# A change to a kernel

A Trainium2 kernel in raw Bass. Each change is traced through the code before it is run; then its result is given, and at the end why.

## The inputs

From the reference program:

~~~python
D_MODEL = 1024
BATCH = 1
SEQ = 1024
DEPTH = 1
DEC_BATCH = 1
DEC_SEQ = 64
PAST_LEN = 2048
CHUNK = 64
Q_BLOCK = 128
A_HEADS = 8
NOPE_DIM = 64
ROPE_DIM = 32
V_DIM = 64
Q_LORA = 384
KV_LORA = 256
ROPE_THETA = 10000.0
SM_SCALE = (NOPE_DIM + ROPE_DIM) ** -0.5
R_HEADS = 8
R_HEAD_DIM = 64
R_WIDTH = R_HEADS * R_HEAD_DIM
DECAY_LORA = 64
AAA_LORA = 64
GATE_LORA = 128
RW_COLS = 3 * R_WIDTH + DECAY_LORA + AAA_LORA + GATE_LORA
MLA_COLS = Q_LORA + KV_LORA + ROPE_DIM
IN_COLS = MLA_COLS + RW_COLS
D_MIX = A_HEADS * V_DIM + R_WIDTH
D_FF = -(-8 * D_MODEL // (3 * 256)) * 256
RMS_EPS = 1e-6
LNX_EPS = 64e-5
kernel_name = 'hybrid_mla_rwkv7_stream_step'
~~~

The reference program's inputs, by name, type and shape:

~~~text
x_prompt: float32 [1, 1024, 1024]
x_sample: float32 [1, 64, 1024]
c_prompt: float32 [1, 1024]
c_sample: float32 [1, 1024]
cache_ckv: float32 [1, 1, 2048, 256]
cache_krope: float32 [1, 1, 2048, 32]
state_wkv: float32 [1, 1, 8, 64, 64]
state_shift: float32 [1, 1, 1792]
ada_w: float32 [1, 1024, 6144]
ada_b: float32 [1, 6144]
norm_g: float32 [1, 4, 1024]
w_in: float32 [1, 1024, 2464]
q_norm_g: float32 [1, 384]
kv_norm_g: float32 [1, 256]
w_uq: float32 [1, 384, 768]
w_uk: float32 [1, 256, 8, 64]
w_uv: float32 [1, 256, 8, 64]
rw_mu: float32 [1, 1792]
rw_w0: float32 [1, 512]
rw_w2: float32 [1, 64, 512]
rw_a0: float32 [1, 512]
rw_a2: float32 [1, 64, 512]
rw_g2: float32 [1, 128, 512]
rw_kk: float32 [1, 512]
rw_ka: float32 [1, 512]
rw_rk: float32 [1, 8, 64]
lnx_g: float32 [1, 512]
lnx_b: float32 [1, 512]
w_out: float32 [1, 1024, 1024]
w_gate: float32 [1, 1024, 2816]
w_up: float32 [1, 1024, 2816]
w_down: float32 [1, 2816, 1024]
~~~

## The kernel

This version passes the check below. Parts that the changes do not touch are left out, as marked.

~~~python
import itertools
from contextlib import ExitStack, contextmanager
import numpy as np
import concourse.bass as bass
from concourse import mybir
F32 = mybir.dt.float32
F32R = mybir.dt.float32r
ALU = mybir.AluOpType
ACT = mybir.ActivationFunctionType
AX_X = mybir.AxisListType.X
P = 128
D = 1024
KD = D // P
TP = 1024
TS = 64
T = TP + TS
PAST = 2048
C = 64
HEADS = 8
PAIRS = HEADS // 2
# ... lines 21 to 23 left out
KQ, KKV = QL // P, KVL // P
RW = 512
KR = RW // P
# ... lines 27 to 30 left out
TM = T + 1
SAMPLE_COL = TP + 1
# ... lines 33 to 38 left out
LEVELS = 6
SF = 6
CHUNKS = TP // C
# ... lines 42 to 48 left out
K_CHUNKS = CH + [(T + 512 * j, 512) for j in range(PAST // 512)]
V_GROUPS = [[0, 1, 2, 3], [4, 5, 6, 7], [8]] + [list(range(9 + 4 * j, 13 + 4 * j)) for j in range(4)]
PROMPT_JOBS = list(reversed(range(TP // C)))
SAMPLE_JOB, SAMPLE_PARTS, SAMPLE_AT = TP // C, 4, 6
SKEYS = TS + PAST
SPART = SKEYS // SAMPLE_PARTS
JOB_ORDER = PROMPT_JOBS[:SAMPLE_AT] + [SAMPLE_JOB] + PROMPT_JOBS[SAMPLE_AT:]
JOBS = len(JOB_ORDER)
def job_groups(job):
    n, most = (job // 2 + 1, 4) if job < SAMPLE_JOB else (1 + PAST // P, 3)
    parts = -(-n // most)
    return [(n * i // parts, n * (i + 1) // parts) for i in range(parts)]
TURNS = [(job, t0, t1) for job in JOB_ORDER for t0, t1 in job_groups(job)]
T_END = {job: i + 1 for i, (job, _, _) in enumerate(TURNS)}
SCORES = [(job, 0) for job in PROMPT_JOBS[:2]]
# ... lines 64 to 71 stand in the diff
assert all(sorted(x) == list(range(min(x), max(x) + 1)) for x in OUT_BLOCKS)
def pair_units(first, last):
    units = [("keys", l, 0) for l in range(len(K_CHUNKS)) if first]
    units += [("query", l, 0) for l in range(2 * len(CH))] + [("value", g, 0) for g in range(len(V_GROUPS))]
    next_keys = [("keys", l, 1) for l in range(len(K_CHUNKS)) if not last]
    scored, out, before = 0, None, None
    blocks = OUT_BLOCKS
    def scores(count):
        nonlocal scored
        new = range(scored, min(scored + count, N_SCORES))
        scored += len(new)
        units.extend(("scores", x, 0) for x in new)
# ... lines 84 to 90 stand in the diff
            units.append(("turn", x, 0))
            if out is not None:
# ... lines 93 to 100 stand in the diff
            if before is not None:
                units.append(("values", before, 0))
                if TURNS[before][0] != job and any(TURNS[before][0] == x[-1] for x in blocks):
                    out = TURNS[before][0]
            before = x
    return units + [("values", before, 0), ("out", JOB_ORDER[-1], 0)] + next_keys
FIRST_UNITS, MID_UNITS, LAST_UNITS = pair_units(True, False), pair_units(False, False), pair_units(False, True)
def unit_counts(units):
    return [int(kind not in ("exp", "norm", "out")) for kind, _, _ in units]
SLOTS = TP // C + 2
SLOT_UNITS, LAST_SLOT_UNITS = 2 + 1 + 2 * (LEVELS - 1), 4
EARLY, LATE = 4, 32
LATE_SPLITS = [3] * 4 + [2] * 10
WB = 6
class Steps:
    def __init__(self, eng, sem):
        self.eng, self.sem, self.base, self.n = eng, sem, 0, 0
# ... lines 118 to 122 left out
    def done(self, ins):
        self.mark(ins)
        self.wait()
    @contextmanager
    def loop(self, count, per):
        start = self.base + self.n
        count = count if isinstance(count, range) else range(count)
        with self.eng.Fori(count[0], count[-1] + 1) as i:
            self.base, self.n = (i * per + (start - count[0] * per) if per else start), 0
            yield i
            assert self.n == per, f"the body makes {self.n} steps, not {per}"
        self.base, self.n = start + len(count) * per, 0
def build(nc, d):
    with ExitStack() as ctx:
        def sem(name):
            return ctx.enter_context(nc.semaphore(name))
        def place(start, *tensors):
            out = []
            for name, shape, *dt in tensors:
                out.append(nc.alloc_sbuf_tensor_at(name, shape, dt[0] if dt else F32, offset=start))
                start += -(-int(np.prod(shape[1:])) * 4 // 32) * 32
            return *out, start
        (con, vec, mod, gains, cs_c, omm, oma, sh_out, sm, krope, rstd, WA) = place(
# ... lines 146 to 149 left out
            ("sh_out", [P, 14, 2]), ("sm", [P, 32]),
            ("krope", [P, T]), ("rstd", [P, T]))
        tile = [P, KD, P]
        wraw0, wraw1, whi0, whi1, wlo0, wlo1, R1 = place(
            WA, ("wraw0", tile), ("wraw1", tile), ("whi0", tile, F32R), ("whi1", tile, F32R), ("wlo0", tile, F32R), ("wlo1", tile, F32R))
        wraw, whi, wlo = [wraw0, wraw1], [whi0, whi1], [wlo0, wlo1]
        hhi, hlo, R2 = place(R1, ("hhi", [P, KD, T], F32R), ("hlo", [P, KD, T], F32R))
        END = nc.sbuf_usable_end
        sq = [P, 4, 364]
        x1, s0, s1, r0, r1, end = place(R2, ("x1", [P, KD, T]), ("sq1_0", sq), ("sq1_1", sq), ("mrow0", [P, P]), ("mrow1", [P, P]))
        sq1, mrow = [s0, s1], [r0, r1]
        assert end <= END
        *slab, end = place(R1, *((f"slab{u}", [P, KD, 512]) for u in range(EARLY)))
        assert end <= R2
        cq, ckv, raw0, raw1, mix, end = place(R2, ("cq", [P, KQ, T]), ("ckv", [P, KKV, T]), ("raw0", [P, TM + 1]), ("raw1", [P, TM + 1]),
                                              ("mix", [P, RW_TILES, TM]))
        raw = [raw0, raw1]
        assert end <= END
        cr0, l0, l1, ends = place(-(-(end - 5 * TM * 4) // 32) * 32, ("cond0", [P, D]), ("late0", [P, D]), ("late1", [P, D]))
        assert ends <= end - 2 * TM * 4
        cr1, end = place(end, ("cond1", [P, D]))
        assert end <= END
        cond, late = [cr0, cr1], [l0, l1]
        RAW_AT = R2 + (KQ + KKV) * T * 4
        MIX_AT = RAW_AT + 2 * (-(-(TM + 1) * 4 // 32) * 32)
        lw, kk, bb, sqr, rn, w2a2, g2, end = place(R1, ("lw", [P, KR, TM]), ("kk", [P, KR, TM]), ("bb", [P, KR, TM]), ("sqr", [P, TM]),
                                                   ("rn", [P, TM]), ("w2a2", [P, RW]), ("g2", [P, RW]))
        assert end <= R2
        sl0, sl1, end = place(WA, ("sq_lat0", sq), ("sq_lat1", sq))
        sq_lat = [sl0, sl1]
        bn0, bn1, go0, go1, tmp, end = place(WA, ("bn0", [P, TM]), ("bn1", [P, TM]), ("go0", [P, TM]), ("go1", [P, TM]), ("tmp", [P, TM]))
        bonus, gout = [bn0, bn1], [go0, go1]
        assert end <= R1
        cum, pinc0, pneg, bk, ar0, vv, gm0, tt0, xt, bktm0, uv, st0, st1, rhs, end = place(
            WA, ("cum", [P, PAIRS, C + 1]), ("pinc0", [P, PAIRS, C + 1]), ("pneg", [P, PAIRS, C]), ("bk", [P, PAIRS, 2 * C]),
            ("ar0", [P, PAIRS, 2 * C]), ("vv", [P, PAIRS, 2, C]), ("gm0", [P, 2, PAIRS, 2 * C]),
            ("tt0", [P, 2, PAIRS, C]),
            ("xt", [P, PAIRS, C]), ("bktm0", [P, PAIRS, P]), ("uv", [P, PAIRS, P]), ("st0", [P, PAIRS, DH]), ("st1", [P, PAIRS, DH]),
            ("rhs", [P, PAIRS, C]))
        state = [st0, st1]
        assert end <= R1
        gm1, end = place(WA - T * 4, ("gm1", [P, 2, PAIRS, 2 * C]))
        assert end <= WA
        nlev, tt1, end = place(RAW_AT, ("nlev", [P, LEVELS, PAIRS, C]), ("tt1", [P, 2, PAIRS, C]))
        assert end <= MIX_AT
        past, kt0, kt1, qt0, qt1, vt, aw, pinc1, end = place(
            R1, ("past", [P, KKV, PAST]), ("kt0", [P, KEYS]), ("kt1", [P, KEYS]), ("qt0", [P, T]), ("qt1", [P, T]), ("vt", [P, 25, P]), ("aw", [P, 1280]),
# ... lines 197 to 206 stand in the diff
        assert end <= OATT_AT
        oatt, _ = place(OATT_AT, ("oatt", [P, PAIRS, T]))
        yt, _ = place(R2, ("yt", [P, KR, T]))
        bon, gat, end = place(MIX_AT, ("bon", [P, KR, T]), ("gat", [P, KR, T]))
        assert end <= OATT_AT
        yn, ysq0, ysq1, end = place(R1, ("yn", [P, KR, T]), ("ysq0", [P, T]), ("ysq1", [P, T]))
        ysq = [ysq0, ysq1]
        assert end <= R2
        m1, x2, s0, s1, end = place(R2, ("m1", [P, KD, T]), ("x2", [P, KD, T]), ("sq2_0", sq), ("sq2_1", sq))
        sq2 = [s0, s1]
        assert end <= END
        acc, ahi, alo, draw, dhi0, dhi1, dlo0, dlo1, sil0, sil1, sil2, end = place(
            R2, ("acc", [P, KD, T]), ("ahi", [P, 4, T], F32R), ("alo", [P, 4, T], F32R), ("draw", [P, D]),
# ... lines 220 to 222 left out
        assert end <= END
        x3, _ = place(R1, ("x3", [P, KD, T]))
        s0, s1, end = place(R1 + KD * T * 4, ("sq3_0", sq), ("sq3_1", sq))
        assert end <= R2
        sq3 = [s0, s1]
        ps = ctx.enter_context(nc.psum_tensor("ps", [P, 8, 512], F32))
        ident = con[:, K_IDENT:K_IDENT + P]
        ones = con[:, K_ONES:K_ONES + P]
        block64 = con[:, K_BLOCK:K_BLOCK + P]
        gmask = con[:, K_GMASK:K_GMASK + P]
        eye2 = con[:, K_EYE2:K_EYE2 + C]
# ... lines 234 to 266 left out
        c_cum, c_exp_a, c_exp, c_ab, c_k, c_v = sem("c_cum"), sem("c_exp_a"), sem("c_exp"), sem("c_ab"), sem("c_k"), sem("c_v")
        c_gmm, c_tr, c_gm, c_tm, c_lev = sem("c_gmm"), sem("c_tr"), sem("c_gm"), sem("c_tm"), sem("c_lev")
        c_xmm, c_xev, c_tmm, c_tev = sem("c_xmm"), sem("c_xev"), sem("c_tmm"), sem("c_tev")
        c_rmm, c_rev, c_umm, c_uev, c_ymm, c_yev, c_smm, c_sev = (sem(n) for n in (
            "c_rmm", "c_rev", "c_umm", "c_uev", "c_ymm", "c_yev", "c_smm", "c_sev"))
        c_uvv = sem("c_uvv")
        state_out = sem("state_out")
        mean_mm, yc_done, ysq_done, var_mm, y_root, y_norm, y_affine = (sem(n) for n in (
            "mean_mm", "yc_done", "ysq_done", "var_mm", "y_root", "y_norm", "y_affine"))
        rw_done = sem("rw_done")
        qkv_norm = sem("qkv_norm")
        past_in, aw_in = sem("past_in"), sem("aw_in")
        krope_put = sem("krope_put")
# ... lines 280 to 286 stand in the diff
        x2_in, x2_done, x2_out = sem("x2_in"), sem("x2_done"), sem("x2_out")
        acc_zero = sem("acc_zero")
        d_in, d_hi, d_lo, down_ready = sem("d_loaded"), sem("d_hi"), sem("d_lo"), sem("down_ready")
        d_added = sem("down_added")
        sil_ready, act_hi, act_lo, prod_ready = sem("silu_ready"), sem("act_hi"), sem("act_lo"), sem("product_ready")
        krope_copied = sem("krope_copied")
        x3_in, scaled, y_done, stored = sem("x3_in"), sem("scaled"), sem("y_done"), sem("stored")
        def start_at_one(eng, *sems):
            for x in sems:
                eng.sem_inc(x, 1)
        OUT_M = (MLA_TILES + RW_TILES) // 2
        FF_M = OUT_M + KD // 2
        END_M = FF_M + 2 * GROUPS
        def segments(c):
            a, n = CH[c]
            b = a + n
            return [(a, n, 0)] if b <= TP else [(a, TP - a, 0), (TP, b - TP, 1)]
        def o_parts(h):
            return [(h[:, 0:KR, :], oatt[:, :, :]), (h[:, KR:KD, :], yt[:, :, :])]
# ... lines 306 to 331 left out
        for r, (name, (k, _)) in enumerate(NORMS.items()):
# ... lines 333 to 345 left out
        def norm_sum(pe, name, sqbuf, c):
# ... lines 347 to 352 left out
            for j in range(per):
                piece = first_piece[name] + c * per + j
                pe.wait_ge(sq_ready, piece + 1)
                for i in range(4 * j, min(4 * j + 4, k)):
                    mm = nc.tensor.matmul(ps[:, 6 + q % 2, 0:n], ones, sqbuf[piece % 2][:, i - 4 * j, 0:n], start=(i == 0), stop=(i == k - 1))
# ... lines 358 to 368 left out
        def norm_recip(dve, name, c):
# ... lines 370 to 372 left out
            nc.vector.reciprocal(rstd[:, a:a + n], rstd[:, a:a + n]).then_inc(rstd_ready, 1)
            dve.wait_ge(rstd_ready, q + 1)
        def probs_of(job):
            return spr if job == SAMPLE_JOB else probs[PROMPT_JOBS.index(job) % 2]
        def tile_rows(job, t):
            if job == SAMPLE_JOB:
                return 8 + t, TS + P * (t - 1) if t else 0, P if t else TS
            return t, P * t, min(P, C * (job + 1) - P * t)
        def score_pieces(x):
            job, part = SCORES[x]
            at, n, step_n = (TP + SPART * part, SPART, SPART // 2) if job == SAMPLE_JOB else (0, C * (job + 1), 512)
            return [(b, at + s, min(step_n, n - s)) for b, s in enumerate(range(0, n, step_n))]
        def score_cols(x):
            job, _ = SCORES[x]
            banks = ps[:, 2 * (x % 2):2 * (x % 2) + 2, :]
            return banks[:, :, 0:SPART // 2] if job == SAMPLE_JOB else banks.rearrange("p a b -> p (a b)")[:, 0:C * (job + 1)]
        NMAX, SUM, RECIP, S_NMAX, S_SUM, S_SCALE, S_ALL, S_TOTAL, S_RECIP = 0, 2, 4, 8, 12, 16, 20, 21, 22
        def at_least(eng, signal, value):
            if not isinstance(value, int) or value > 0:
                eng.wait_ge(signal, value)
# ... lines 393 to 398 left out
        def interleave(one, costs, other, steps_other):
            done, work = 0, 0
            for cost in costs:
                next(one)
                work += cost
                while done * sum(costs) < work * steps_other:
                    next(other)
                    done += 1
# ... lines 407 to 410 left out
        def _(sp):
# ... lines 412 to 449 left out
            def spill(field, j, row):
                sp.dma_start(d["scan"][0:CHUNKS, :, field, j, :].rearrange("c p t -> p c t"),
                             row[:, 0:TP].rearrange("p (c t) -> p c t", t=C)).then_inc(scan_out, 16)
                sp.dma_start(d["scan"][CHUNKS, :, field, j, :], row[:, SAMPLE_COL:TM]).then_inc(scan_out, 16)
            def spill_row(name, j, row, signal):
                sp.dma_start(d[name][j, :, 0:TP], row[:, 0:TP]).then_inc(signal, 16)
                sp.dma_start(d[name][j, :, TP:T], row[:, SAMPLE_COL:TM]).then_inc(signal, 16)
# ... lines 457 to 515 left out
            sp.wait_ge(o_ev, len(OUT_BLOCKS) * PAIRS + 1)
# ... lines 517 to 527 left out
            for c, (a, n) in enumerate(CH):
# ... lines 529 to 534 left out
            for c, (a, n) in enumerate(CH):
# ... lines 536 to 538 left out
            def load_down(g, u, first=False):
                if not first:
                    sp.wait_ge(d_lo, 2 * g + u)
                sp.dma_start(draw[:, :], d["w_down"][bass.ds((2 * g + u) * P, P), :]).then_inc(d_in, 16)
# ... lines 543 to 563 left out
            for c, (a, n) in enumerate(CH):
# ... lines 565 to 571 left out
        def _(pool):
# ... lines 573 to 587 left out
            def prepare(f, u):
# ... lines 589 to 591 left out
                for e in range(2):
                    r = slice(64 * e, 64 * e + 64)
                    k_half = bk[r, :, C * (1 - e):C * (1 - e) + C]
                    nc.gpsimd.tensor_tensor(k_half, cin[u][r, 4, :, :], pneg[r, :, :], ALU.mult).then_inc(c_k, 1)
            def slot_pool(s, u):
                if not isinstance(s, int) or s <= CHUNKS:
                    pool.wait_ge(c_gm, 2 * s + 2 + 1)
                    pool.wait_ge(c_xmm, LEVELS * s + 1)
                    for l in range(LEVELS):
                        for e in range(2):
                            r = slice(64 * e, 64 * e + 64)
                            lv = con[r, K_LEVEL + C * l:K_LEVEL + C * l + C].unsqueeze(1).broadcast_to([64, PAIRS, C])
                            nc.gpsimd.tensor_tensor(nlev[r, l, :, :], gm[u][r, e, :, 0:C], lv, ALU.mult).then_inc(c_lev, 1)
# ... lines 605 to 623 left out
        def _(act):
# ... lines 625 to 677 left out
            def put_chunks(u, m, place):
                for c in range(3):
                    act.wait_ge(out_ready[u], 3 * m + c + 1)
                    parts = place(c)
                    for j, (dst, a, n) in enumerate(parts):
                        ins = nc.scalar.copy(dst, ps[:, 3 * u + c, a:a + n])
# ... lines 684 to 701 left out
            def raw_place(u):
                def place(c):
                    a, n = CH[c]
                    if c < 2:
                        return [(raw[u][:, 1 + a:1 + a + n], 0, n)]
                    return [(raw[u][:, 1 + a:1 + TP], 0, TP - a), (raw[u][:, TM + 1 - TS:TM + 1], TP - a, TS)]
                return place
            def raw_rows(m, j, u, first=False):
                if not first:
                    act.wait_ge(mix_done, j - 1)
                step.mark(nc.scalar.copy(raw[u][:, TP + 1:TP + 2], vec[:, bass.ds(j + V_SHIFT, 1)]))
# ... lines 713 to 715 left out
                step.mark(nc.scalar.copy(sh_out[:, bass.ds(j, 1), :].rearrange("p a b -> p (a b)"), raw[u][:, TP:TM + 1:TM - TP]))
                nc.scalar.mul(mix[:, bass.ds(j, 1), :].rearrange("p a b -> p (a b)"), raw[u][:, 0:TM],
                              vec[:, bass.ds(j + V_MU, 1)]).then_inc(raw_ready, 1)
# ... lines 719 to 723 left out
            with step.loop(3, 6) as i:
# ... lines 725 to 744 left out
            for j in range(KR):
                for s, (dst, vcol) in enumerate(((lw, V_W0), (bb, V_A0))):
                    act.wait_ge(lora_mm, 2 * j + s + 1)
                    nc.scalar.activation(dst[:, j, :].rearrange("p (c n) -> p c n", c=3), ps[:, 3 * s:3 * s + 3, 0:CM], ACT.Sigmoid,
# ... lines 749 to 769 left out
            def prepare_scalar(f, u):
                act.wait_ge(c_cum, f + 1)
                act.wait_ge(c_k, 2 * f + 1)
                at_least(act, c_ab, f)
                at_least(act, c_sev, f)
# ... lines 775 to 796 left out
            def slot_scalar(s, u):
# ... lines 798 to 809 left out
                at_least(act, c_smm, s)
# ... lines 811 to 837 left out
            def attend_scalar(hp, units):
                for kind, x, ahead in units:
                    if kind == "keys":
# ... lines 841 to 850 left out
            def put_keys(l, hp):
                dst, n = K_CHUNKS[l]
                act.wait_ge(kp_mm, 7 * hp + l + 1)
                nc.scalar.copy(kt[0][0:64, dst:dst + n], ps[0:64, l % 4, 0:n]).then_inc(ka_ev, 1)
# ... lines 855 to 859 left out
                tiles = V_GROUPS[g]
                act.wait_ge(vp_mm, 7 * hp + g + 1)
                rows = TS if tiles == [8] else P
                nc.scalar.copy(vt[0:rows, tiles[0]:tiles[-1] + 1, :],
                               ps[0:rows, (7 + g) % 4, 0:P * len(tiles)].rearrange("p (a b) -> p a b", b=P)).then_inc(v_ev, 1)
            def exponentials(x, hp):
                job, part = SCORES[x]
                act.wait_ge(nmax, N_SCORES * hp + x + 1)
                if job == SAMPLE_JOB:
                    act.wait_ge(t_mm, N_TURNS * hp + 1)
                    dst, at = spr[:, SPART * part:SPART * part + SPART].rearrange("p (a b) -> p a b", a=2), part
                    stats = (S_NMAX + part, S_SUM + part)
                else:
# ... lines 873 to 878 stand in the diff
                if job == SAMPLE_JOB and part == SAMPLE_PARTS - 1:
                    act.wait_ge(smp_max, hp + 1)
                    nc.scalar.activation(sm[:, S_SCALE:S_SCALE + SAMPLE_PARTS], sm[:, S_NMAX:S_NMAX + SAMPLE_PARTS], ACT.Exp,
                                         bias=sm[:, S_ALL:S_ALL + 1], scale=-1.0).then_inc(smp_scale, 1)
            def put_probs(x, hp):
                _, t0, t1 = TURNS[x]
                at_least(act, o_mm, N_TURNS * hp + x - RING + 1 + 1)
                act.wait_ge(t_mm, N_TURNS * hp + x + 1 + 1)
                nc.scalar.copy(pt[:, x % RING, 0:P * (t1 - t0)], ps[:, 4, 0:P * (t1 - t0)]).then_inc(t_ev, 1)
            prepare_scalar(0, 0)
            interleave(attend_scalar(0, FIRST_UNITS), unit_counts(FIRST_UNITS), slots(slot_scalar, FIRST_SLOTS), slot_units(FIRST_SLOTS))
            with step.loop(range(1, PAIRS - 1), 4 * 3) as hp:
                interleave(attend_scalar(hp, MID_UNITS), unit_counts(MID_UNITS), slots(slot_scalar, MID_SLOTS, 4 * hp), slot_units(MID_SLOTS))
# ... lines 892 to 900 left out
            for j in range(KR):
                act.wait_ge(var_mm, j + 1)
                for c, (a, n) in enumerate(CH):
# ... lines 904 to 915 left out
            act.wait_ge(o_ev, len(OUT_BLOCKS) * PAIRS + 1)
            act.wait_ge(rw_done, KR)
            for dst, src in o_parts(hhi):
                nc.scalar.copy(dst, src).then_inc(osplit_hi, 1)
# ... lines 920 to 939 left out
            def gate(g, slot, j, first=False, last=False):
                m = 2 * g + FF_M + j
                q = 6 * g + 3 * j
                for c, (a, n) in enumerate(CH):
# ... lines 944 to 951 left out
                for c, (a, n) in enumerate(CH):
# ... lines 953 to 971 left out
            for c, (a, n) in enumerate(CH):
# ... lines 973 to 979 left out
                for i, (k, b, w, s) in enumerate(parts):
# ... lines 981 to 987 left out
        def _(dve):
            step = Steps(dve, v_step)
            start_at_one(dve, c_gm, c_sev, o_ev, qd_ev, d_added)
            dve.wait_ge(vec_in, 16)
            dve.wait_ge(const_in, 16)
            step.mark(nc.vector.tensor_scalar(omm[:, :], vec[:, V_MU:V_MU + 14], -1.0, 1.0, ALU.mult, ALU.add))
            step.mark(nc.vector.tensor_scalar(oma[:, :], vec[:, V_KA:V_KA + 4], -1.0, 1.0, ALU.mult, ALU.add))
            def times_rstd(dst, src, c):
                a, n = CH[c]
                nc.vector.tensor_tensor(dst[:, :, a:a + n], src[:, :, a:a + n], over_tiles(rstd[:, a:a + n], KD), ALU.mult).then_inc(xn_ready, 1)
# ... lines 998 to 1001 left out
            def affine_half(src, c, gain, shift, count):
                for k in range(KD // 2, KD):
                    for b, w, s in segments(c):
                        ins = nc.vector.tensor_scalar(src[:, k, b:b + w], src[:, k, b:b + w], gains[:, gain, k, s:s + 1], mod[:, shift + k, s:s + 1],
                                                      ALU.mult, ALU.add)
# ... lines 1007 to 1013 left out
            def gain(which, at0, plus, last=False):
                g = vec[:, V_NORM + 8 * which:V_NORM + 8 * which + 8].unsqueeze(2).broadcast_to([P, 8, 2])
                ins = nc.vector.scalar_tensor_tensor(out=gains[:, which, :, :], in0=mod[:, at0:at0 + 8, :], scalar=plus, in1=g,
                                                     op0=ALU.add, op1=ALU.mult)
# ... lines 1018 to 1032 left out
            def late_modulation(count):
                for t in itertools.islice(late_tiles, count):
                    dve.wait_ge(late_in[t % 2], 16 * (t // 2 + 1))
                    for s in range(2):
                        if t or s:
                            dve.wait_ge(late_step, 2 * t + s)
                        nc.vector.scalar_tensor_tensor(out=ps[:, 6:8, :].rearrange("p a b -> p (a b)"), in0=late[t % 2][:, :], scalar=1.0, in1=cond[s][:, :],
                                                       op0=ALU.mult, op1=ALU.mult, accum_out=mod[:, 4 * EARLY + t, s:s + 1]).then_inc(late_step, 1)
            for n in range(MLA_TILES):
# ... lines 1042 to 1044 left out
                if n == MLA_TILES - 1:
                    dve.wait_ge(bank_free[u], 3 * m + 3)
                    step.mark(nc.vector.tensor_tensor(krope[64:96, :], mix[64:96, 12, 0:T], cs[64:96, :], ALU.mult))
                    step.done(nc.vector.tensor_tensor(mix[64:96, 13, 0:T], mix[96:128, 12, 0:T], cs[96:128, :], ALU.mult))
                    nc.vector.tensor_tensor(krope[64:96, :], krope[64:96, :], mix[64:96, 13, 0:T], ALU.add).then_inc(krope_put, 1)
                    dve.wait_ge(krope_put, 1)
            def shift_mix(j, u):
                dve.wait_ge(raw_ready, j + 1)
                m2 = mix[:, bass.ds(j, 1), :].rearrange("p a b -> p (a b)")
                nc.vector.scalar_tensor_tensor(out=m2, in0=raw[u][:, 1:TM + 1], scalar=omm[:, bass.ds(j, 1)], in1=m2,
                                               op0=ALU.mult, op1=ALU.add).then_inc(mix_done, 1)
# ... lines 1056 to 1076 left out
            for name, src, k, v0 in (("q", cq, KQ, V_QG), ("kv", ckv, KKV, V_KVG)):
                for c, (a, n) in enumerate(CH):
                    norm_recip(dve, name, c)
                    dve.wait_ge(sq_used, first_piece[name] + c + 1)
                    for t in range(k):
                        ins = nc.vector.scalar_tensor_tensor(out=src[:, t, a:a + n], in0=src[:, t, a:a + n], scalar=vec[:, v0 + t:v0 + t + 1],
                                                             in1=rstd[:, a:a + n], op0=ALU.mult, op1=ALU.mult)
# ... lines 1084 to 1091 left out
            for j in range(KR):
                nc.vector.tensor_scalar(kk[:, j, :], mix[:, KR + j, :], vec[:, V_KK + j:V_KK + j + 1], None, ALU.mult).then_inc(kk_raw, 1)
                dve.wait_ge(lora_ev, 2 * j + 2)
                dve.wait_ge(kk_raw, j + 1)
                step.done(nc.vector.tensor_scalar(tmp[:, :], bb[:, j, :], vec[:, V_KA + j:V_KA + j + 1], oma[:, j:j + 1], ALU.mult, ALU.add))
                step.done(nc.vector.tensor_tensor(mix[:, KR + j, :], mix[:, KR + j, :], tmp[:, :], ALU.mult))
# ... lines 1098 to 1100 left out
                nc.vector.scalar_tensor_tensor(out=bonus[j % 2][:, :], in0=mix[:, j, :], scalar=vec[:, V_RK + j:V_RK + j + 1], in1=mix[:, KR + j, :],
                                               op0=ALU.mult, op1=ALU.mult).then_inc(bonus_raw, 1)
                dve.wait_ge(kk_root, j + 1)
                step.done(nc.vector.tensor_scalar(rn[:, :], rn[:, :], 1e-12, None, ALU.max))
                step.done(nc.vector.reciprocal(rn[:, :], rn[:, :]))
                dve.wait_ge(kk_sq, j + 1)
                step.done(nc.vector.tensor_tensor(kk[:, j, :], kk[:, j, :], rn[:, :], ALU.mult))
                nc.vector.tensor_tensor(bb[:, j, :], bb[:, j, :], kk[:, j, :], ALU.mult).then_inc(pre_done, 1)
                dve.wait_ge(bonus_mm, j + 1)
                nc.vector.tensor_tensor(thirds(bonus[j % 2][:, :]), ps[:, 3:6, 0:CM], thirds(mix[:, 2 * KR + j, :]), ALU.mult).then_inc(bonus_done, 1)
            def prepare_sums(f, u):
                dve.wait_ge(cin_in[u], 8 * f + 16 - 8 * u)
                dve.wait_ge(c_exp, f + 1)
                for p in range(PAIRS):
                    ins = nc.vector.tensor_tensor_scan(cum[:, p, 1:C + 1], ones[:, 0:C], cin[u][:, 0, p, :], 0.0, ALU.mult, ALU.add)
# ... lines 1116 to 1119 left out
            def prepare_rows(f, u):
# ... lines 1121 to 1123 left out
                at_least(dve, c_ymm, f)
                step.mark(nc.vector.tensor_tensor(a[:, :, 0:C], x[:, 1, :, :], pinc[u][:, :, 0:C], ALU.mult))
                step.mark(nc.vector.tensor_tensor(a[:, :, C:2 * C], x[:, 3, :, :], pinc[u][:, :, 1:C + 1], ALU.mult))
                step.mark(nc.vector.tensor_tensor(bk[0:64, :, 0:C], x[0:64, 2, :, :], pneg[0:64, :, :], ALU.mult))
                nc.vector.tensor_tensor(bk[64:128, :, C:2 * C], x[64:128, 2, :, :], pneg[64:128, :, :], ALU.mult).then_inc(c_ab, 1)
            def causal(j, u):
                dve.wait_ge(c_lev, 2 * LEVELS * j + 1)
                at_least(dve, c_ymm, j)
                for e in range(2):
                    dve.wait_ge(c_gmm, 2 * j + e + 1)
                    nc.vector.tensor_tensor(gm[u][:, e, :, :], ps[:, WB + e, :].rearrange("p (a b) -> p a b", a=PAIRS),
                                            gmask.unsqueeze(1).broadcast_to([P, PAIRS, P]), ALU.mult).then_inc(c_gm, 1)
            def invert_first(j, u):
                eye4 = eye2.unsqueeze(1).broadcast_to([P, PAIRS, C])
                dve.wait_ge(c_lev, 2 * LEVELS * j + 2 + 1)
                at_least(dve, c_umm, j)
# ... lines 1140 to 1149 left out
            def next_state(i, u, last):
# ... lines 1151 to 1153 left out
                step.done(nc.vector.tensor_tensor(st[:, :, :], st[:, :, :], ps[:, WB + 1, 0:PAIRS * DH].rearrange("p (a b) -> p a b", a=PAIRS), ALU.add))
                nc.vector.tensor_tensor(st[:, :, :], st[:, :, :], pinc[u][:, :, C:C + 1].broadcast_to([P, PAIRS, DH]), ALU.mult).then_inc(c_sev, 1)
# ... lines 1156 to 1191 left out
            def job_max(x, hp):
                job, part = SCORES[x]
                dve.wait_ge(s_mm, N_SCORES * hp + x + 1)
                if job == SAMPLE_JOB:
                    nc.vector.tensor_reduce(sm[:, S_NMAX + part:S_NMAX + part + 1], score_cols(x), mybir.AxisListType.XY, ALU.max,
                                            negate=True).then_inc(nmax, 1)
                    if part == SAMPLE_PARTS - 1:
                        dve.wait_ge(nmax, N_SCORES * hp + x + 1)
                        nc.vector.tensor_reduce(sm[:, S_ALL:S_ALL + 1], sm[:, S_NMAX:S_NMAX + SAMPLE_PARTS], AX_X, ALU.min).then_inc(smp_max, 1)
                else:
                    u = PROMPT_JOBS.index(job) % 2
                    nc.vector.tensor_reduce(sm[:, NMAX + u:NMAX + u + 1], score_cols(x), AX_X, ALU.max, negate=True).then_inc(nmax, 1)
            def job_norm(job, hp):
                dve.wait_ge(p_exp, N_SCORES * hp + S_END[job])
                if job == SAMPLE_JOB:
                    scale = sm[:, S_SCALE:S_SCALE + SAMPLE_PARTS]
                    sums = sm[:, S_SUM:S_SUM + SAMPLE_PARTS]
                    dve.wait_ge(smp_scale, hp + 1)
                    step.done(nc.vector.tensor_tensor(sums, sums, scale, ALU.mult))
                    step.done(nc.vector.tensor_reduce(sm[:, S_TOTAL:S_TOTAL + 1], sums, AX_X, ALU.add))
                    step.done(nc.vector.reciprocal(sm[:, S_RECIP:S_RECIP + 1], sm[:, S_TOTAL:S_TOTAL + 1]))
# ... lines 1213 to 1229 stand in the diff
                nc.vector.tensor_copy(kt[1][0:64, dst:dst + n], ps[64:128, l % 4, 0:n]).then_inc(kd_ev, 1)
            def put_query(l, hp):
                e, (a, n) = l // 3, CH[l % 3]
                dve.wait_ge(qp_mm, 6 * hp + l + 1)
                dve.wait_ge(qd_ev, 6 * hp + l + 1)
                step.mark(nc.vector.scalar_tensor_tensor(out=rtmp[0][64:96, 0:n], in0=ps[64:96, 4 + l % 2, 0:n], scalar=SCALE,
                                                         in1=cs[64:96, a:a + n], op0=ALU.mult, op1=ALU.mult))
                step.done(nc.vector.scalar_tensor_tensor(out=rtmp[1][64:96, 0:n], in0=ps[96:128, 4 + l % 2, 0:n], scalar=SCALE,
                                                         in1=cs[96:128, a:a + n], op0=ALU.mult, op1=ALU.mult))
                nc.vector.tensor_tensor(qt[e][64:96, a:a + n], rtmp[0][64:96, 0:n], rtmp[1][64:96, 0:n], ALU.add).then_inc(qd_ev, 1)
            def attend_vector(hp, units):
                for kind, x, ahead in units:
                    if kind == "keys":
                        put_keys(x, hp + ahead)
                    elif kind == "query":
                        put_query(x, hp)
                    elif kind == "scores":
                        job_max(x, hp)
                    elif kind == "norm":
                        job_norm(x, hp)
                    elif kind == "out":
                        put_out(x, hp)
                    yield
            dve.wait_ge(state_ready, 4)
# ... lines 1254 to 1260 stand in the diff
            dve.wait_ge(y_back, 16 * KR)
            for j in range(KR):
                for c, (a, n) in enumerate(CH):
                    dve.wait_ge(mean_mm, 3 * j + c + 1)
                    ins = nc.vector.scalar_tensor_tensor(out=yt[:, j, a:a + n], in0=ps[:, c, 0:n], scalar=-1.0 / DH, in1=yt[:, j, a:a + n],
                                                         op0=ALU.mult, op1=ALU.add)
                    if c < 2:
                        step.mark(ins)
                ins.then_inc(yc_done, 1)
            step.wait()
            dve.wait_ge(yc_done, KR)
            for j in range(KR):
                dve.wait_ge(y_root, j + 1)
                step.done(nc.vector.reciprocal(yn[:, j, :], yn[:, j, :]))
                dve.wait_ge(ysq_done, j + 1)
                nc.vector.tensor_tensor(yt[:, j, :], yt[:, j, :], yn[:, j, :], ALU.mult).then_inc(y_norm, 1)
            dve.wait_ge(bg_back, 32)
            for j in range(KR):
                dve.wait_ge(y_affine, j + 1)
                step.done(nc.vector.tensor_tensor(yt[:, j, :], yt[:, j, :], bon[:, j, :], ALU.add))
                nc.vector.tensor_tensor(yt[:, j, :], yt[:, j, :], gat[:, j, :], ALU.mult).then_inc(rw_done, 1)
            dve.wait_ge(o_ev, len(OUT_BLOCKS) * PAIRS + 1)
            dve.wait_ge(rw_done, KR)
            for i, (dst, src) in enumerate(o_parts(hlo)):
                dve.wait_ge(osplit_hi, i + 1)
                hi = o_parts(hhi)[i][0].bitcast(F32)
                nc.vector.tensor_tensor(dst, src, hi, ALU.subtract).then_inc(osplit_lo, 1)
# ... lines 1288 to 1291 left out
            def residual(dst, src, which, c, signal):
                parts = [(k, b, w, s) for k in range(KD) for b, w, s in segments(c)]
                for i, (k, b, w, s) in enumerate(parts):
                    ins = nc.vector.scalar_tensor_tensor(out=dst[:, k, b:b + w], in0=src[:, k, b:b + w], scalar=gains[:, which, k, s:s + 1],
                                                         in1=dst[:, k, b:b + w], op0=ALU.mult, op1=ALU.add)
# ... lines 1297 to 1301 left out
            for c, (a, n) in enumerate(CH):
                norm_recip(dve, "m", c)
                step.done(nc.vector.tensor_tensor(m1[:, :, a:a + n], m1[:, :, a:a + n], over_tiles(rstd[:, a:a + n], KD), ALU.mult))
# ... lines 1305 to 1321 left out
            def product(g, slot, j, last=False, adding=None):
# ... lines 1323 to 1326 left out
                for c, (a, n) in enumerate(CH):
                    dve.wait_ge(sil_ready, q + c + 1)
                    dve.wait_ge(out_ready[1], 3 * m + c + 1)
                    nc.vector.tensor_tensor(sil[c][:, 0:n], sil[c][:, 0:n], ps[:, 3 + c, 0:n], ALU.mult).then_inc(prod_ready, 1)
# ... lines 1331 to 1367 left out
            def finish(c):
# ... lines 1369 to 1371 left out
                for j in range(2):
                    h = slice(4 * j, 4 * j + 4)
                    step.done(nc.vector.tensor_tensor(acc[:, h, a:a + n], acc[:, h, a:a + n], over_tiles(rstd[:, a:a + n], 4), ALU.mult))
# ... lines 1375 to 1385 left out
        def _(pe):
            def before_small():
                pe.sem_inc(waited, 1)
            start_at_one(pe, c_tr, c_xmm, c_ymm, c_smm, c_tmm, c_umm, t_mm, o_mm, down_ready)
# ... lines 1390 to 1444 left out
            def block_sum(src, b, signal):
                for c in range(3):
                    mm = nc.tensor.matmul(ps[:, b + c, 0:CM], block64, src[:, CM * c:CM * c + CM], start=True, stop=True)
# ... lines 1448 to 1461 left out
            def per_head():
                return [(p, e, slice(64 * e, 64 * e + 64)) for p in range(PAIRS) for e in range(2)]
            def products(j, u):
                pe.wait_ge(c_ab, j + 1)
                pe.wait_ge(c_k, 2 * j + 2 + 1)
                at_least(pe, c_tev, LEVELS * j)
                at_least(pe, c_sev, j)
                at_least(pe, c_yev, j)
                before_small()
                for e in range(2):
                    r = slice(64 * e, 64 * e + 64)
# ... lines 1473 to 1564 left out
            def scores(x, hp):
                job, _ = SCORES[x]
                q0 = TP if job == SAMPLE_JOB else C * job
                if x >= 2:
                    pe.wait_ge(p_exp, N_SCORES * hp + x - 1)
                else:
                    pe.wait_ge(v_ev, 7 * hp + 7)
                    pe.wait_ge(kd_ev, 7 * hp + 7)
                    pe.wait_ge(qa_ev, 6 * hp + 6)
                    pe.wait_ge(qd_ev, 6 * hp + 6 + 1)
                before_small()
                for b, k0, n in score_pieces(x):
                    for e in range(2):
                        mm = nc.tensor.matmul(ps[64 * e:64 * e + 64, 2 * (x % 2) + b, 0:n], qt[e][0:96, q0:q0 + C], kt[e][0:96, k0:k0 + n],
                                              start=True, stop=True)
# ... lines 1580 to 1586 stand in the diff
                    _, k0, rows = tile_rows(job, t)
                    mm = nc.tensor.transpose(ps[0:rows, 4, P * (t - t0):P * (t - t0) + P], probs_of(job)[:, k0:k0 + rows], ident)
                mm.then_inc(t_mm, 1)
            def values(x, hp):
                job, t0, t1 = TURNS[x]
# ... lines 1592 to 1597 stand in the diff
                for t in range(t0, t1):
                    at, _, rows = tile_rows(job, t)
                    for e in range(2):
# ... lines 1601 to 1606 stand in the diff
                if l == 0:
                    pe.wait_ge(aw_in, 16 * hp + 16)
                    at_least(pe, p_exp, N_SCORES * hp)
                if l >= 4:
                    pe.wait_ge(ka_ev, 7 * hp + l - 3)
                    pe.wait_ge(kd_ev, 7 * hp + l - 3)
                before_small()
                for k in range(KKV):
                    src = ckv[:, k, dst:dst + n] if l < 3 else past[:, k, dst - T:dst - T + n]
                    for h in range(2):
                        w = 768 + P * k + 64 * h
                        mm = nc.tensor.matmul(ps[64 * h:64 * h + 64, l % 4, 0:n], aw[:, w:w + 64], src, start=(k == 0), stop=(k == KKV - 1))
                mm.then_inc(kp_mm, 1)
            def query(l, hp):
                e, (a, n) = l // 3, CH[l % 3]
                if l == 0:
                    at_least(pe, t_ev, N_TURNS * hp)
                elif l == 1:
                    pe.wait_ge(o_ev, len(OUT_BLOCKS) * hp + 1)
# ... lines 1626 to 1635 left out
            def value(g, hp):
# ... lines 1637 to 1643 left out
                for x, t in enumerate(tiles):
# ... lines 1645 to 1650 left out
            def attend_tensor(hp, units):
                for kind, x, ahead in units:
                    if kind == "keys":
                        keys(x, hp + ahead)
# ... lines 1655 to 1658 left out
                    elif kind == "scores":
                        scores(x, hp)
# ... lines 1661 to 1672 left out
            pe.wait_ge(o_ev, len(OUT_BLOCKS) * PAIRS + 1)
            pe.wait_ge(c_yev, CHUNKS + 1 + 1)
            for j in range(KR):
                for c, (a, n) in enumerate(CH):
                    if j:
                        pe.wait_ge(yc_done, j)
                    nc.tensor.matmul(ps[:, c, 0:n], block64, yt[:, j, a:a + n], start=True, stop=True).then_inc(mean_mm, 1)
            pe.wait_ge(yc_done, KR)
            for j in range(KR):
# ... lines 1682 to 1684 left out
                for c, (a, n) in enumerate(CH):
                    mm = nc.tensor.matmul(ps[:, 3 + c, 0:n], block64, ysq[j % 2][:, a:a + n], start=True, stop=True)
# ... lines 1687 to 1710 left out
            def ff_project(g, j, u):
                m = 2 * g + FF_M + j
                pe.wait_ge(w_lo, 2 * m + u + 1)
                for c, (a, n) in enumerate(CH):
# ... lines 1715 to 1753 left out
def shape_table():
# ... lines 1755 to 1769 left out
    pos = np.concatenate([np.arange(TP), PAST + np.arange(TS)]).astype(np.float32)
# ... lines 1771 to 1775 left out
def kernel(**inputs):
# ... lines 1777 to 1834 left out
    return (c(y[None, :TP]), c(y[None, TP:]), c(ckv[None, None, :TP]), c(krope[None, None, :TP]), c(wkv[None, None, 0]), c(shift[None, None, 0]),
            c(ckv[None, None, TP:]), c(krope[None, None, TP:]), c(wkv[None, None, 1]), c(shift[None, None, 1]))
~~~

## The check

Each version is built for the chip and then run in the instruction-level simulator with its race detector on. The run must end, and the outputs must be finite and agree with the reference within bounds. A version can fail by a data race, a semaphore race, a deadlock, NaN or inf, wrong values, a read of memory that it has not written, or a refusal by the build. The simulator fills memory that was never written with NaN and refuses most reads of bytes that still belong to an earlier tile. The race detector takes semaphore waits and drains, with what follows from them, as order. Queue order serves between TensorE's matmuls and transposes, except in the row-tile case below; on another engine it does not order a compute instruction's write after an earlier compute instruction's read, whatever the distance. It also counts as data races, when nothing orders them, two engines on one PSUM bank and 32-partition quadrant, reads included; two matmuls from different row tiles of one tiling mode into one bank and quadrant; and two Pool instructions in which different Q7 cores both read or both write the same 16 partitions, the cores being counted from each operand's start partition. A wait on an engine's compute instruction covers its earlier compute instructions. Most reads of SBUF or PSUM bytes last written under another tensor's name are refused, padding included.

## Change 1, to the kernel above

~~~diff
--- before.py
+++ after.py
@@ -64,8 +64,8 @@
 for at, next_job in enumerate(PROMPT_JOBS[2:]):
     SCORES += [(next_job, 0)] + [(SAMPLE_JOB, at)] * (at < SAMPLE_PARTS)
 S_END = {job: i + 1 for i, (job, _) in enumerate(SCORES)}
-P_END = {job: i + 1 + (SAMPLE_PARTS - 1) * (i >= SAMPLE_AT) for i, job in enumerate(JOB_ORDER)}
-N_SCORES, N_TURNS, N_NORMS, RING = len(SCORES), len(TURNS), P_END[JOB_ORDER[-1]], 3
+R_END = {job: i + 1 for i, job in enumerate(PROMPT_JOBS)}
+N_SCORES, N_TURNS, N_PROMPT, RING = len(SCORES), len(TURNS), len(PROMPT_JOBS), 3
 assert N_SCORES % 2 == 0 and N_TURNS % RING == 0
 OUT_BLOCKS = [JOB_ORDER[0:3], JOB_ORDER[3:6], [SAMPLE_JOB], JOB_ORDER[7:11], JOB_ORDER[11:15], JOB_ORDER[15:17]]
 OUT_AT = {job: (i, min(block)) for i, block in enumerate(OUT_BLOCKS) for job in block}
@@ -84,7 +84,7 @@
         if not new and next_keys:
             units.append(next_keys.pop(0))
         return [("exp", x, 0) for x in new]
-    units += scores(2) + [("norm", JOB_ORDER[0], 0)]
+    units += scores(2)
     for i, job in enumerate(JOB_ORDER):
         groups = [x for x, turn in enumerate(TURNS) if turn[0] == job]
         for x in groups:
@@ -93,8 +93,10 @@
                 units.append(("out", out, 0))
                 out = None
             if x == groups[0]:
-                if i + 1 < JOBS:
-                    units.append(("norm", JOB_ORDER[i + 1], 0))
+                if job != SAMPLE_JOB:
+                    units.append(("norm", job, 0))
+                if JOB_ORDER[(i + 1) % JOBS] == SAMPLE_JOB:
+                    units.append(("norm", SAMPLE_JOB, 0))
                 exps = [] if job == SAMPLE_JOB else scores(2 if i < SAMPLE_PARTS else 1)
             if x == groups[-1]:
                 units += exps
@@ -197,10 +199,11 @@
             ("pinc1", [P, PAIRS, C + 1]))
         kt, qt = [kt0, kt1], [qt0, qt1]
         assert end <= R2
-        ci0, ci1, yb0, yb1, vz0, vz1, ar1, bktm1, pr0, pr1, spr, pt, rt0, rt1, end = place(
+        ci0, ci1, yb0, yb1, vz0, vz1, ar1, bktm1, pr0, pr1, spr, pt, rt0, rt1, rdiag, rrows, end = place(
             MIX_AT, ("ci0", [P, SF, PAIRS, C]), ("ci1", [P, SF, PAIRS, C]), ("yb0", [P, PAIRS, C]), ("yb1", [P, PAIRS, C]),
             ("vz0", [P, PAIRS, P]), ("vz1", [P, PAIRS, P]), ("ar1", [P, PAIRS, 2 * C]), ("bktm1", [P, PAIRS, P]),
-            ("pr0", [P, TP]), ("pr1", [P, TP]), ("spr", [P, SKEYS]), ("pt", [P, RING, 4 * P]), ("rt0", [P, 364]), ("rt1", [P, 364]))
+            ("pr0", [P, TP]), ("pr1", [P, TP]), ("spr", [P, SKEYS]), ("pt", [P, RING, 4 * P]), ("rt0", [P, 364]), ("rt1", [P, 364]),
+            ("rdiag", [P, 3, C]), ("rrows", [P, 4 * C]))
         pinc, ar, gm, tt, bktm, vz = [pinc0, pinc1], [ar0, ar1], [gm0, gm1], [tt0, tt1], [bktm0, bktm1], [vz0, vz1]
         cin, ybuf, probs, rtmp = [ci0, ci1], [yb0, yb1], [pr0, pr1], [rt0, rt1]
         OATT_AT = (END - PAIRS * T * 4) // 32 * 32
@@ -280,7 +283,8 @@
         ka_ev, kd_ev, kp_mm = sem("k_even_evicted"), sem("k_odd_evicted"), sem("k_mm")
         qp_mm, qa_ev, qd_ev = sem("q_mm"), sem("q_nope_evicted"), sem("q_rope_evicted")
         vp_mm, v_ev = sem("v_mm"), sem("v_evicted")
-        s_mm, nmax, p_exp, p_norm = sem("scores_ready"), sem("negmax_ready"), sem("exp_ready"), sem("probs_ready")
+        s_mm, nmax, p_exp, recip_put = sem("scores_ready"), sem("negmax_ready"), sem("exp_ready"), sem("reciprocals_ready")
+        smp_norm = sem("sample_scaled")
         smp_max, smp_scale = sem("sample_negmax_ready"), sem("sample_scale_ready")
         t_mm, t_ev, o_mm, o_ev = sem("probs_t_ready"), sem("probs_t_evicted"), sem("out_heads_ready"), sem("out_evicted")
         osplit_hi, osplit_lo = sem("osplit_hi"), sem("osplit_lo")
@@ -873,6 +877,7 @@
                     u = PROMPT_JOBS.index(job) % 2
                     before = PROMPT_JOBS.index(job) - 2
                     act.wait_ge(t_mm, N_TURNS * hp + (T_END[PROMPT_JOBS[before]] if before >= 0 else 0) + 1)
+                    at_least(act, recip_put, N_PROMPT * hp + before + 1 if before >= 0 else N_PROMPT * hp)
                     dst, stats = probs[u][:, 0:C * (job + 1)], (NMAX + u, SUM + u)
                 nc.scalar.activation(dst, score_cols(x), ACT.Exp, bias=sm[:, stats[0]:stats[0] + 1],
                                      accum_out=sm[:, stats[1]:stats[1] + 1]).then_inc(p_exp, 1)
@@ -1213,17 +1218,23 @@
                     step.done(nc.vector.tensor_scalar(scale, scale, sm[:, S_RECIP:S_RECIP + 1], None, ALU.mult))
                     for part in range(SAMPLE_PARTS):
                         keys = spr[:, SPART * part:SPART * part + SPART]
-                        nc.vector.tensor_scalar(keys, keys, sm[:, S_SCALE + part:S_SCALE + part + 1], None, ALU.mult).then_inc(p_norm, 1)
+                        nc.vector.tensor_scalar(keys, keys, sm[:, S_SCALE + part:S_SCALE + part + 1], None, ALU.mult).then_inc(smp_norm, 1)
                 else:
-                    u = PROMPT_JOBS.index(job) % 2
-                    recip, keys = sm[:, RECIP + u:RECIP + u + 1], probs[u][:, 0:C * (job + 1)]
-                    step.done(nc.vector.reciprocal(recip, sm[:, SUM + u:SUM + u + 1]))
-                    nc.vector.tensor_scalar(keys, keys, recip, None, ALU.mult).then_inc(p_norm, 1)
+                    i = PROMPT_JOBS.index(job)
+                    recip = sm[:, RECIP + i % 3:RECIP + i % 3 + 1]
+                    step.done(nc.vector.reciprocal(recip, sm[:, SUM + i % 2:SUM + i % 2 + 1]))
+                    at_least(dve, o_mm, N_TURNS * hp + (T_END[PROMPT_JOBS[i - 3]] if i >= 3 else 0) + 1)
+                    nc.vector.tensor_scalar(rdiag[:, i % 3, :], eye2, recip, None, ALU.mult).then_inc(recip_put, 1)
             def put_out(job, hp):
                 block, low = OUT_AT[job]
                 a, n = C * low, C * len(OUT_BLOCKS[block])
                 dve.wait_ge(o_mm, N_TURNS * hp + T_END[job] + 1)
-                nc.vector.tensor_copy(oatt[:, bass.ds(hp, 1), a:a + n].rearrange("p a b -> p (a b)"), ps[:, 5, 0:n]).then_inc(o_ev, 1)
+                dst = oatt[:, bass.ds(hp, 1), a:a + n].rearrange("p a b -> p (a b)")
+                if job == SAMPLE_JOB:
+                    nc.vector.tensor_copy(dst, ps[:, 5, 0:n]).then_inc(o_ev, 1)
+                else:
+                    step.done(nc.vector.tensor_copy(rrows[:, 0:n], ps[:, 5, 256:256 + n]))
+                    nc.vector.tensor_tensor(dst, ps[:, 5, 0:n], rrows[:, 0:n], ALU.mult).then_inc(o_ev, 1)
             def put_keys(l, hp):
                 dst, n = K_CHUNKS[l]
                 dve.wait_ge(kp_mm, 7 * hp + l + 1)
@@ -1254,7 +1265,7 @@
             prepare_sums(0, 0)
             prepare_rows(0, 0)
             interleave(attend_vector(0, FIRST_UNITS), unit_counts(FIRST_UNITS), slots(slot_vector, FIRST_SLOTS), slot_units(FIRST_SLOTS))
-            with step.loop(range(1, PAIRS - 1), 12 + len(PROMPT_JOBS) + 4 + 4 * 8) as hp:
+            with step.loop(range(1, PAIRS - 1), 12 + len(PROMPT_JOBS) + 4 + len(OUT_BLOCKS) - 1 + 4 * 8) as hp:
                 interleave(attend_vector(hp, MID_UNITS), unit_counts(MID_UNITS), slots(slot_vector, MID_SLOTS, 4 * hp), slot_units(MID_SLOTS))
             dve.wait_ge(state_in, 16)
             interleave(attend_vector(PAIRS - 1, LAST_UNITS), unit_counts(LAST_UNITS), slots(slot_vector, LAST_SLOTS), slot_units(LAST_SLOTS))
@@ -1580,7 +1591,10 @@
                 mm.then_inc(s_mm, 1)
             def turn(x, hp):
                 job, t0, t1 = TURNS[x]
-                pe.wait_ge(p_norm, N_NORMS * hp + P_END[job])
+                if job == SAMPLE_JOB:
+                    pe.wait_ge(smp_norm, SAMPLE_PARTS * hp + SAMPLE_PARTS)
+                else:
+                    pe.wait_ge(p_exp, N_SCORES * hp + S_END[job])
                 at_least(pe, t_ev, N_TURNS * hp + x)
                 before_small()
                 for t in range(t0, t1):
@@ -1592,6 +1606,8 @@
                 n = job_groups(job)[-1][1]
                 pe.wait_ge(t_ev, N_TURNS * hp + x + 1)
                 block, low = OUT_AT[job]
+                if t1 == n and job != SAMPLE_JOB:
+                    pe.wait_ge(recip_put, N_PROMPT * hp + R_END[job])
                 if t0 == 0 and job == OUT_BLOCKS[block][0]:
                     pe.wait_ge(o_ev, len(OUT_BLOCKS) * hp + block + 1)
                 before_small()
@@ -1601,6 +1617,11 @@
                         r = slice(64 * e, 64 * e + 64)
                         mm = nc.tensor.matmul(ps[r, 5, C * (job - low):C * (job - low) + C], vt[0:rows, at, r], pt[0:rows, x % RING, P * (t - t0) + 64 * e:P * (t - t0) + 64 * e + 64],
                                               start=(t == 0), stop=(t == n - 1))
+                if t1 == n and job != SAMPLE_JOB:
+                    at = 256 + C * (job - low)
+                    for e in range(2):
+                        r = slice(64 * e, 64 * e + 64)
+                        mm = nc.tensor.matmul(ps[r, 5, at:at + C], block64[:, r], rdiag[:, (R_END[job] - 1) % 3, :], start=True, stop=True)
                 mm.then_inc(o_mm, 1)
             def keys(l, hp):
                 dst, n = K_CHUNKS[l]
~~~

### Trace

1. Hunks in order.
- `P_END`/`N_NORMS` go; `R_END` and `N_PROMPT` = 16 come.
- The opening norm unit goes. Each prompt job's norm now follows its own first turn; the sample's stays under job 10.
- New SBUF tiles `rdiag` [P,3,64] and `rrows` [P,256], after `rt1`.
- `p_norm` is split into `recip_put` and `smp_norm`.
- ACT exponentials gain a `recip_put` wait.
- `job_norm` writes reciprocals to sm columns 4..6 and diagonals to `rdiag`, with an `o_mm` wait.
- `put_out` multiplies bank 5 by `rrows`.
- The DVE loop step count gains 5.
- PE `turn` waits on `p_exp` or `smp_norm`.
- PE `values` waits on `recip_put` and adds two matmuls into bank 5, columns 256 and up.

2. Constants. JOB_ORDER is 15..10, 16, 9..0. SCORES is 15, 14, 13, S0, 12, S1, 11, S2, 10, S3, 9, 8, ... 0, twenty entries. `R_END[15]`=1, `R_END[0]`=16. Norm units were 1+16 and are now 16+1, all of cost zero, so interleaving totals are unchanged.

3. Is the arithmetic right? `rdiag[p,c]` = eye2[p,c]·recip[p]. The product with `block64[:, r]` gives output row m of half e, column c, the sum over p in half e, which is recip[64e+c]. The mean step's `-1.0 / DH` shows block64 holds ones, and `eye4` uses eye2 as an identity in each half. The value matmul has V dimension on partitions r and that head's queries on columns, so the factor matches by column. Scaling after the linear sum equals scaling the probabilities; unnormalised exps are at most 1 and fit fp32. The sample remains scaled in `spr` and is only copied.

4. Does bank 5 hold it? The longest prompt block has 4 jobs: values take 0:256, reciprocals 256:512. Block [1,0] uses 0:128 and 256:384. The Trainium skill, on PSUM, says `first_mm` clears bits and not data over bank × quadrants. The extra `start=True` matmuls come after `t == n - 1`, so the group is finished and never accumulates again; the next job starts its own. Contraction is K=128 from partition 0, outputs at partitions 0 or 64; the value matmuls also start at row 0, so no two different row tiles meet.

5. Is every reciprocal column written before `put_out`? `o_mm` is now attached to the last reciprocal matmul, still one increment per turn. `T_END[job] + 1` for the block's last job covers the block. `put_out` reads one PSUM operand per instruction: the copy, then `ps` with SBUF `rrows`, legal for VectorE.

6. Can PE write bank 5 during the two reads? The next block's first `values` waits `o_ev >= 6*hp + block + 1`, which counts the final multiply (o_ev starts at 1). The copy before it is waited by `step.done`. Query l==1 of the next pair waits `o_ev >= 6*hp+1`. Closed.

7. `rrows` rewritten while an older multiply reads it? The later copy waits `o_mm` of its block, whose first values waited `o_ev` of the previous block. Block 3 (9,8,7,6) waits hp*6+4, so block 1's multiply is covered. Across pairs block 0 waits 6*hp+1.

8. `rdiag` slot reuse. For i=3 slot 0, DVE waits `o_mm >= T_END[15]+1`, after PE's read for job 15. For i=15 the wait is on index 12. For i<3 in the next pair it is N_TURNS*hp+1, every turn of the former pair. At hp=0 the value is 1, met by `start_at_one`. PE's read is behind `recip_put >= 16*hp + R_END[job]`.

9. The recip column in sm is written before that `o_mm` wait. Does anything order it after the tensor_scalar of i-3? The norm waits `p_exp` for its own job, and that exp waited `recip_put >= 16*hp + before + 1` = i-1, i.e. norms 0..i-2 finished. For i=0,1 the wait is 16*hp, all former norms. That covers the recip column, and `SUM + i%2`, read by norm i-2 before exp i overwrites it. Columns 4..6 miss S_NMAX at 8.

10. Probabilities: DVE no longer writes `pr0`/`pr1`. PE waits `p_exp >= 20*hp + S_END[job]`; ACT rewrites them after `t_mm` of `T_END` of i-2. The sample wait 4*hp+4 matches four `smp_norm` increments per pair, and all are DVE's. Sample statistics keep their own `smp_max`, `smp_scale` and `t_mm` waits.

11. Deadlock? At i=0 the order is turn 0 (needs exp 0), norm 15, scores 13 and S0, then their exps; exp 13 needs norm 15, already earlier. At i=4 (job 11) exp of 9 (index 6) needs norm index 4 = job 11, same step and earlier. At i=7 exp of 7 (index 8) needs norm index 6 = job 9, earlier. Norm index i needs values of i-3, whose last unit falls by the first turn of a job before this norm. `values` for a job's last turn needs that job's norm, earlier. Sample norm at i=5 needs S3's exp, issued at i=3. `put_out` needs values, which need only earlier norms. Every wait points to an earlier unit. With one group per job (jobs 7..0), out comes after the next turn and before that block's first values, so it also holds.

12. Steps per DVE body: 12 query, 16 reciprocals, 4 sample, 5 prompt outs (6 blocks less the sample), 32 slots. The constant agrees.

13. Space. Growth is 768+1024 = 1792 bytes. From R2: MIX_AT at 30528, old tiles 48256, new 50048, oatt 17408, so 97984 is needed. END and the constants' sizes are partly left out, so the limit cannot be formed. From visible pieces the tiles below R2 take roughly 112 to 113 KB, against the Trainium skill's SBUF figure of about 208 KiB usable, leaving at most some 2 KB over.

14. Bytes underneath. The new tiles sit at MIX_AT+48256..50048, inside old mix tile 11. `rt1` ends in the same tile, and DVE's first norm comes after `cin_in`, whose tiles replace mix; the SP lines that order the spills are left out. Later, `sq2_1` reuses the bytes only after waits on all `o_ev`. Both tiles are fully written under their own names before reads.

15. Weighing: no fault found. The riskiest access is the rewrite of the sm statistics and recip column, closed by `at_least(act, recip_put, ...)` in exponentials; for bank 5 it is the `o_ev` wait. What remains is the SBUF margin, with H next if the hidden constants are larger than estimated. The forecast is a pass.

Verdict before the run: it passes the check (chance of passing: 87 in 100).

### Result

The version passed the check. It also gave the right result on a Trainium2 chip.

## Why change 1 passed

A near version failed with a data race:

~~~text
PsumBankConflict: PSUM bank conflict (core 0): PE WRITE(ps) and the earlier PE WRITE(ps) both use PSUM bank 5, partitions 64-95, and nothing orders them: the earlier instruction is PE instruction #2198 and engine PE is only synchronized with PE instructions through #2163. PSUM collision: two Tensor Engine matmuls from different row tiles (stationary operands at SBUF partitions 0 and 64, tiling mode 64x64) write the same PSUM bank quadrant (partitions 64-127 and 64-127) without ordering. The PE array runs different row tiles of one tiling mode concurrently; on trn2 this is NRT error 1004 (PSUM_COLLISION) at 4 or more fp32 columns per matmul and silently wrong sums at 1-2 columns.
[cut]
~~~

From that version to this one:

~~~diff
--- before.py
+++ after.py
@@ -1607,4 +1607,6 @@
                 pe.wait_ge(t_ev, N_TURNS * hp + x + 1)
                 block, low = OUT_AT[job]
+                if t1 == n and job != SAMPLE_JOB:
+                    pe.wait_ge(recip_put, N_PROMPT * hp + R_END[job])
                 if t0 == 0 and job == OUT_BLOCKS[block][0]:
                     pe.wait_ge(o_ev, len(OUT_BLOCKS) * hp + block + 1)
@@ -1617,9 +1619,8 @@
                                               start=(t == 0), stop=(t == n - 1))
                 if t1 == n and job != SAMPLE_JOB:
-                    pe.wait_ge(recip_put, N_PROMPT * hp + R_END[job])
                     at = 256 + C * (job - low)
                     for e in range(2):
                         r = slice(64 * e, 64 * e + 64)
-                        mm = nc.tensor.matmul(ps[r, 5, at:at + C], ones[r, 0:C], rdiag[r, (R_END[job] - 1) % 3, :], start=True, stop=True)
+                        mm = nc.tensor.matmul(ps[r, 5, at:at + C], block64[:, r], rdiag[:, (R_END[job] - 1) % 3, :], start=True, stop=True)
                 mm.then_inc(o_mm, 1)
             def keys(l, hp):
~~~

The easiest place to break is the pair of reciprocal matmuls that follow the values straight into bank 5.

For an even prompt job `tile_rows` gives a last tile of 64 rows. `vt[0:rows, at, r]` is then a K=64 stationary operand at partition 0, and for e=1 it writes partitions 64-127. The near version followed it with `ones[r, 0:C]`, which for e=1 is K=64 from partition 64 into the same partitions. The message reports exactly this geometry: stationary operands at 0 and 64, mode 64x64, bank 5, partitions 64-127. The pair is likely this one, since the message gives only #2198. Different columns do not help, because the conflict is per bank and quadrant.

The near version's `recip_put` wait between the two did not order them, as that signal comes from DVE and its `o_mm` wait reaches only job i-3.

The passing line `block64[:, r], rdiag[:, ...]` contracts all 128 partitions from partition 0, so no second row tile exists. The zeros outside each half keep the sums apart.

The rule is in the message, and the Trainium skill's PSUM page agrees: two TensorE writes from different row tiles of one tiling mode into one bank and quadrant need ordering.

The trace in hindsight. Step 4 decided it: "Contraction is K=128 from partition 0" and the value matmuls "also start at row 0". That is the property the near version lacked. It did not spell out that even jobs end on a K=64 value matmul.

Recounted and right: 48256 and 50048 bytes, 97984 bytes from R2, five added DVE steps, and the `recip_put` value i-1.

Step 13's "roughly 112 to 113 KB" below R2 was a guess resting on left-out sizes; the build's success settles that it fits. Step 14 leaned on left-out SP lines for the bytes under the new tiles; the pass settles that in the simulator. The run on the chip gave the right result.

To carry over. When a small matmul is added after others into one PSUM bank and quadrant, compare the start partition and K of both stationary operands, including the short last tile. Operands starting at partitions 0 and 64 in one tiling mode need ordering, even at different columns.
